# A change to a kernel

A Trainium2 kernel in Tile. Each change is traced through the code before it is run; then its result is given, and at the end why.

## The inputs

From the reference program:

~~~python
D_MODEL = 1024
BATCH = 1
SEQ = 1024
DEPTH = 1
CHUNK = 64
N_PAST_CHUNKS = 8
BAND = (N_PAST_CHUNKS + 1) * CHUNK
ATT_HEADS = 8
ATT_HEAD_DIM = 64
ATT_WIDTH = ATT_HEADS * ATT_HEAD_DIM
MAX_REL = 256
N_REL = 2 * MAX_REL + 1
DN_HEADS = 4
DN_HEAD_DIM = 128
DN_WIDTH = DN_HEADS * DN_HEAD_DIM
CONV_K = 4
D_FF = 4 * D_MODEL
EPS = 1e-6
SPLITS = [ATT_WIDTH, 2 * ATT_WIDTH, 3 * ATT_WIDTH,
          3 * ATT_WIDTH + 3 * DN_WIDTH,
          3 * ATT_WIDTH + 4 * DN_WIDTH,
          3 * ATT_WIDTH + 4 * DN_WIDTH + DN_HEADS]
IN_COLS = 3 * ATT_WIDTH + 4 * DN_WIDTH + 2 * DN_HEADS
kernel_name = "hymba_chunkattn_gdn_hybrid"
_drawn_inputs = setup_inputs
def setup_inputs(seed: int = 0) -> dict:
    key = jax.random.key(seed)
    ks = jax.random.split(key, 16)
    f32 = jnp.float32
    def nrm(k, shape, s):
        return jax.random.normal(k, shape, f32) * s
    x = nrm(ks[0], (BATCH, SEQ, D_MODEL), 1.0)
    mix_norm_gain = 1.0 + nrm(ks[1], (DEPTH, D_MODEL), 0.05)
    w_in = nrm(ks[2], (DEPTH, D_MODEL, IN_COLS), D_MODEL ** -0.5)
    att_q_gain = 1.0 + nrm(ks[3], (DEPTH, ATT_HEAD_DIM), 0.05)
    att_k_gain = 1.0 + nrm(ks[4], (DEPTH, ATT_HEAD_DIM), 0.05)
    rel_bias = nrm(ks[5], (DEPTH, ATT_HEADS, N_REL), 0.2)
    att_out_gain = 1.0 + nrm(ks[6], (DEPTH, ATT_WIDTH), 0.05)
    dn_conv_w = nrm(ks[7], (DEPTH, CONV_K, 3 * DN_WIDTH), CONV_K ** -0.5)
    dn_a_log = jnp.log(jax.random.uniform(ks[8], (DEPTH, DN_HEADS), f32, 1.0, 16.0))
    dt = jnp.exp(jax.random.uniform(ks[9], (DEPTH, DN_HEADS), f32,
                                    float(np.log(1e-3)), float(np.log(1e-1))))
    dn_dt_bias = dt + jnp.log(-jnp.expm1(-dt))
    dn_out_gain = 1.0 + nrm(ks[10], (DEPTH, DN_HEAD_DIM), 0.05)
    w_out = nrm(ks[11], (DEPTH, D_MODEL, D_MODEL), D_MODEL ** -0.5)
    ffn_norm_gain = 1.0 + nrm(ks[12], (DEPTH, D_MODEL), 0.05)
    w_ff1 = nrm(ks[13], (DEPTH, D_MODEL, D_FF), D_MODEL ** -0.5)
    w_ff2 = nrm(ks[14], (DEPTH, D_FF, D_MODEL), D_FF ** -0.5)
    return {"x": x, "mix_norm_gain": mix_norm_gain, "w_in": w_in,
            "att_q_gain": att_q_gain, "att_k_gain": att_k_gain, "rel_bias": rel_bias,
            "att_out_gain": att_out_gain, "dn_conv_w": dn_conv_w, "dn_a_log": dn_a_log,
            "dn_dt_bias": dn_dt_bias, "dn_out_gain": dn_out_gain, "w_out": w_out,
            "ffn_norm_gain": ffn_norm_gain, "w_ff1": w_ff1, "w_ff2": w_ff2}
def setup_inputs(seed=0):
    import zlib
    import numpy as np
    out = dict(_drawn_inputs(seed))
    spreads = {}
    factors = {'dn_out_gain': 2.783, 'att_k_gain': 2.688}
    for name, (base, spread) in spreads.items():
        noise = np.random.default_rng([zlib.crc32(name.encode()), seed]).standard_normal(out[name].shape)
        drawn = base * np.exp(spread * noise) if base else spread * noise
        out[name] = __import__('jax').numpy.asarray(drawn.astype(out[name].dtype))
    for name, factor in factors.items():
        out[name] = (out[name] * factor).astype(out[name].dtype)
    return out
~~~

## The kernel

This version passes the check below. Parts that the changes do not touch are left out, as marked.

~~~python
from contextlib import ExitStack
import concourse.bass as bass
import concourse.tile as tile
from concourse import bass_utils, mybir
from concourse.masks import make_identity
from concourse._compat import with_exitstack
F32 = mybir.dt.float32
F32R = mybir.dt.float32r
AF = mybir.ActivationFunctionType
ALU = mybir.AluOpType
AX = mybir.AxisListType
P = 128
SEQ = 1024
DM = 1024
NKT = DM // P
NT = SEQ // P
TH = 512
TPH = TH // P
ATT_H = 8
ATT_D = 64
MAX_REL = 256
DN_H = 4
CONV_K = 4
DFF = 4 * DM
FB = 512
EPS = 1e-6
NEG = -1.0e30
AQ, AK, AV = 0, 512, 1024
# ... lines 29 to 35 stand in the diff
    ctx: ExitStack,
    tc: tile.TileContext,
    x: bass.AP,
    mix_gain: bass.AP,
    w_in: bass.AP,
    q_gain: bass.AP,
    k_gain: bass.AP,
    bias_win: bass.AP,
    att_gain: bass.AP,
    conv_w: bass.AP,
# ... lines 46 to 53 left out
):
    nc = tc.nc
    PS = bass.MemoryType.PSUM
    cpool = ctx.enter_context(tc.tile_pool(name="cpool", bufs=1))
    wpool = ctx.enter_context(tc.tile_pool(name="wpool", bufs=N_W))
    pages = ctx.enter_context(tc.tile_pool(name="pages", bufs=N_PAGES))
    spool = ctx.enter_context(tc.tile_pool(name="spool", bufs=24))
    dram = ctx.enter_context(tc.tile_pool(name="dram", bufs=1, space=bass.MemoryType.DRAM))
    ps_a = ctx.enter_context(tc.tile_pool(name="ps_a", bufs=3, space=PS))
    ps_t = ctx.enter_context(tc.tile_pool(name="ps_t", bufs=2, space=PS))
    ps_o = ctx.enter_context(tc.tile_pool(name="ps_o", bufs=1, space=PS))
# ... lines 65 to 70 stand in the diff
        return pool.tile([P, 512], F32, tag="bk", name=name)
    def b4(ap):
        return ap.rearrange("p (a b) -> p a b", a=4)
    ident = cpool.tile([P, P], F32, name="ident")
    make_identity(nc, ident)
    tri_u = cpool.tile([P, P], F32, name="tri_u")
    tri_l = cpool.tile([P, P], F32, name="tri_l")
    tri_s = cpool.tile([P, P], F32, name="tri_s")
    ones = cpool.tile([P, P], F32, name="ones")
    nc.gpsimd.memset(ones, 1.0)
    for t, pat, cm, base in ((tri_u, 1, -1, 0), (tri_l, -1, 1, 0), (tri_s, -1, 1, -1)):
# ... lines 82 to 85 left out
    tri_ur = cpool.tile([P, P], F32R, name="tri_ur")
    tri_sr = cpool.tile([P, P], F32R, name="tri_sr")
    nc.vector.tensor_copy(tri_ur, tri_u)
    nc.vector.tensor_copy(tri_sr, tri_s)
    mhalf = cpool.tile([P, 16], F32, name="mhalf")
    nc.gpsimd.memset(mhalf, -0.5)
    def rsqrt(ss, n, scale, eps, name):
        v = small(name + "_v", n)
        nc.gpsimd.tensor_scalar(v, ss, scale, eps, ALU.mult, ALU.add)
# ... lines 95 to 97 left out
        nc.gpsimd.tensor_tensor(t, y, y, ALU.mult)
        nc.gpsimd.tensor_tensor(t, t, v, ALU.mult)
        nc.gpsimd.tensor_scalar(t, t, -0.5, 1.5, ALU.mult, ALU.add)
        r = small(name + "_r", n)
        nc.gpsimd.tensor_tensor(r, y, t, ALU.mult)
        return r
    def split(src, hi, lo, hi_eng, lo_eng):
        if hi_eng is nc.scalar:
            nc.scalar.copy(hi, src)
        else:
            hi_eng.tensor_copy(hi, src)
        lo_eng.tensor_tensor(lo, src, hi.bitcast(F32), ALU.subtract)
    lo_turn = [0]
    def load_w(src, name):
        raw = wpool.tile([P, 512], F32, tag="wr", name=name + "_r", bufs=3)
        nc.sync.dma_start(out=raw, in_=src)
        hi = wpool.tile([P, 512], F32R, tag="wh", name=name + "_h")
        lo = wpool.tile([P, 512], F32R, tag="wl", name=name + "_l")
        lo_turn[0] += 1
        split(raw, hi, lo, nc.scalar, nc.gpsimd if lo_turn[0] % 2 else nc.vector)
        return hi, lo
    def mm3(ps, terms):
        n = 3 * len(terms)
        i = 0
        for (ah, al), (bh, bl) in terms:
            for a, b in ((ah, bh), (ah, bl), (al, bh)):
                nc.tensor.matmul(ps, a, b, start=(i == 0), stop=(i == n - 1))
                i += 1
    def norm_t(xp, gain, dst, col, name):
        ss = small(name + "_ss", 2)
        for j in range(2):
            sq = page(f"{name}_sq{j}")
            nc.scalar.activation(sq, xp[j], AF.Square, accum_out=ss[:, j:j + 1])
        st = small(name + "_st", 1)
        nc.gpsimd.tensor_tensor(st, ss[:, 0:1], ss[:, 1:2], ALU.add)
        r = rsqrt(st, 1, 1.0 / DM, EPS, name)
        for j in range(2):
            xs = page(f"{name}_xs{j}")
            nc.vector.scalar_tensor_tensor(xs, xp[j], r, gain[j], ALU.mult, ALU.mult)
            tp = bank(ps_t, f"{name}_tp{j}")
            for i in range(4):
                nc.tensor.transpose(tp[:, i * P:(i + 1) * P], xs[:, i * P:(i + 1) * P], ident)
            for i in range(4):
                hi, lo = dst[4 * j + i]
# ... lines 142 to 151 stand in the diff
        return t
    mgain = row_gain(mix_gain, "mgain")
    gq = row_load(q_gain, ATT_D, "gq")
    gk = row_load(k_gain, ATT_D, "gk")
    gqk = cpool.tile([P, ATT_D], F32, name="gqk")
    nc.vector.scalar_tensor_tensor(gqk, gq, ATT_D ** -0.5, gk, ALU.mult, ALU.mult)
    again = row_load(att_gain, 512, "again")
    dtb = row_load(dt_bias, DN_H, "dtb")
    nea = row_load(a_log, DN_H, "nea")
    nc.scalar.activation(nea, nea, AF.Exp)
    nc.vector.tensor_scalar(nea, nea, -1.0, None, ALU.mult)
    cw = cpool.tile([P, 12, CONV_K], F32, name="cw")
    nc.sync.dma_start(out=cw, in_=conv_w)
    nc.vector.tensor_scalar(cw, cw, 0.5, None, ALU.mult)
    dng = cpool.tile([P, 1], F32, name="dng")
    nc.sync.dma_start(out=dng, in_=dn_gain)
    tails = cpool.tile([P, 12, 3], F32, name="tails")
    nc.gpsimd.memset(tails, 0.0)
    wab = cpool.tile([P, NKT, 8], F32, name="wab")
# ... lines 171 to 199 stand in the diff
    def proj_T(u, w, ct, name):
        ps = bank(ps_a, name)
        s = slice(ct * P, (ct + 1) * P)
        mm3(ps, [((w[k][0][:, s], w[k][1][:, s]), u[k]) for k in range(NKT)])
        return ps
    def proj_N(u, w, t, name):
        ps = bank(ps_a, name)
# ... lines 207 to 223 stand in the diff
            if hf == 0:
                nc.gpsimd.tensor_copy(tails[:, i, :], raw[:, 512:515])
            y = page(n + "_y")
            nc.vector.tensor_scalar(y, raw[:, 0:512], cw[:, i, 0:1], None, ALU.mult)
# ... lines 228 to 248 stand in the diff
        for t in range(TPH):
            s = slice(t * P, (t + 1) * P)
            for k in range(NKT):
                for i in range(2):
                    nc.tensor.matmul(ps[:, t * 16:(t + 1) * 16], u[k][i][:, s], wab2[:, k, :],
                                     start=(k == 0 and i == 0), stop=(k == NKT - 1 and i == 1))
        pv = ps[:, 0:64].rearrange("p (t c) -> p t c", c=16)
        lo = small(f"ablo{hf}", 16).rearrange("p (t c) -> p t c", c=4)
        hi = small(f"abhi{hf}", 16).rearrange("p (t c) -> p t c", c=4)
        a = small(f"a{hf}", 16)
# ... lines 259 to 261 left out
        nc.scalar.copy(lo, pv[:, :, 8:12])
        nc.vector.tensor_tensor(a3, pv[:, :, 0:4], lo, ALU.add)
        nc.scalar.copy(hi, pv[:, :, 12:16])
        nc.vector.tensor_tensor(b3, pv[:, :, 4:8], hi, ALU.add)
        nc.vector.tensor_tensor(a3, a3, dtb.unsqueeze(1).broadcast_to([P, 4, 4]), ALU.add)
        m = small(f"am{hf}", 16)
        nc.scalar.activation(m, a, AF.Abs)
        nc.scalar.activation(m, m, AF.Exp, scale=-1.0)
        nc.scalar.activation(m, m, AF.Ln, bias=1.0)
        g = small(f"gd{hf}", 16)
        nc.vector.scalar_tensor_tensor(g, a, 0.0, m, ALU.max, ALU.add)
        g3 = g.rearrange("p (t c) -> p t c", c=4)
        nc.vector.tensor_tensor(g3, g3, nea.unsqueeze(1).broadcast_to([P, 4, 4]), ALU.mult)
        beta = cpool.tile([P, 16], F32, name=f"beta{hf}")
        e = small(f"be{hf}", 16)
        nc.scalar.activation(e, b, AF.Exp, scale=-1.0)
        nc.vector.tensor_scalar(e, e, 1.0, None, ALU.add)
        nc.vector.reciprocal(beta, e)
        dps = bank(ps_o, f"dec{hf}")
        for i, m_ in enumerate((tri_u, tri_s, ones)):
            nc.tensor.matmul(dps[:, i * 16:(i + 1) * 16], m_, g, start=True, stop=True)
        edec = cpool.tile([P, 3, 16], F32, name=f"edec{hf}")
        nc.scalar.activation(edec.rearrange("p a b -> p (a b)"), dps[:, 0:48], AF.Exp)
        nbe = cpool.tile([P, 16], F32, name=f"nbe{hf}")
        nc.vector.scalar_tensor_tensor(nbe, beta, -1.0, edec[:, 0, :], ALU.mult, ALU.mult)
        gh = cpool.tile([P, 16], F32R, name=f"gh{hf}")
        gl = cpool.tile([P, 16], F32, name=f"gl{hf}")
# ... lines 289 to 297 stand in the diff
                ps = proj_N(u, w, t, n + "_ps")
                if kind == "v":
                    vs = page(n + "_s")
                    nc.scalar.copy(vs, ps)
                    nc.sync.dma_start(out=v_dr[tt], in_=vs)
                    continue
                sq = page(n + "_sq")
                nc.scalar.activation(sq, ps, AF.Square)
                ss = small(n + "_ss", 8)
                nc.vector.tensor_reduce(ss, sq.rearrange("p (h d) -> p h d", d=ATT_D), AX.X, ALU.add)
                r = rsqrt(ss, 8, 1.0 / ATT_D, EPS, n)
                qn = page(n + "_n")
                q3 = qn.rearrange("p (h d) -> p h d", d=ATT_D)
                nc.vector.tensor_tensor(
                    q3, ps.rearrange("p (h d) -> p h d", d=ATT_D),
                    r.unsqueeze(2).broadcast_to([P, 8, ATT_D]), ALU.mult)
                if kind == "q":
                    nc.gpsimd.tensor_tensor(
                        q3, q3, gqk.unsqueeze(1).broadcast_to([P, 8, ATT_D]), ALU.mult)
                tp = bank(ps_t, n + "_tp")
                for i in range(4):
# ... lines 319 to 345 stand in the diff
                kps = tp
            nr = cpool.tile([P, 8], F32, name=n + "_nr")
            nc.gpsimd.tensor_copy(nr, rsqrt(ssk, 8, 1.0, EPS, n))
# ... lines 349 to 405 stand in the diff
            nc.vector.tensor_tensor(
# ... lines 407 to 421 stand in the diff
                nc.sync.dma_start(
# ... lines 423 to 441 stand in the diff
            nc.tensor.transpose(tp[0:64, h * 64:h * 64 + 64], Y4[0:64, h, 0:64], ident[0:64, 0:64])
        x1 = page(n + "_x1")
# ... lines 444 to 477 stand in the diff
                nc.vector.scalar_tensor_tensor(
# ... lines 479 to 508 stand in the diff
            nc.vector.tensor_reduce(ss, b4(sq), AX.X, ALU.add)
            qs = small(n + "_qs", 4)
            nc.gpsimd.tensor_scalar(qs, pr["nr"][:, 4:8], P ** -0.5, None, ALU.mult)
            q2 = small(n + "_q2", 4)
            nc.gpsimd.tensor_tensor(q2, qs, qs, ALU.mult)
# ... lines 514 to 554 stand in the diff
            w = nk * P
            sums = small(n + "_sum", 16)
            po = bank(ps_o, n + "_o")
            m1 = small(n + "_m1", 8).rearrange("p (e i) -> p e i", e=2)
            nm = small(n + "_nm", 8).rearrange("p (e i) -> p e i", e=2)
            sd = [bank(ps_a, f"{n}_sd{e}") for e in range(2)]
            for pp in range(4):
                ps_ = slice(pp * P, (pp + 1) * P)
                for e in range(2):
                    es = slice(64 * e, 64 * e + 64)
                    nc.tensor.matmul(sd[e][:, ps_], qT[es, ps_], kT[t][es, ps_], start=True, stop=True)
            s2 = [page(f"{n}_s2{e}") for e in range(2)]
            for e in range(2):
                nc.vector.tensor_tensor(s2[e], sd[e], bias2[e], ALU.add)
                nc.vector.tensor_reduce(nm[:, e, :], b4(s2[e]), AX.X, ALU.max, negate=True)
            s1 = {}
            for pp in range(4):
                ps_ = slice(pp * P, (pp + 1) * P)
                if nk:
                    bk = [bank(ps_a, f"{n}_s1{pp}{e}") for e in range(2)]
                    for j in range(nk):
                        for e in range(2):
                            es = slice(64 * e, 64 * e + 64)
                            nc.tensor.matmul(bk[e][:, j * P:(j + 1) * P], qT[es, ps_],
                                             kT[k0 + j][es, ps_], start=True, stop=True)
                    for e in range(2):
                        h = 2 * pp + e
                        sp = page(f"{n}_sp{h}")
                        nc.vector.tensor_tensor_reduce(
                            sp[:, 0:w], bk[e][:, 0:w], bias1[h][:, 512 - w:512],
                            1.0, -3.0e38, ALU.add, ALU.max, m1[:, e, pp:pp + 1])
                        s1[h] = sp
                    nc.vector.scalar_tensor_tensor(nm[:, :, pp], m1[:, :, pp], -1.0, nm[:, :, pp],
                                                   ALU.mult, ALU.min)
                for e in range(2):
                    h = 2 * pp + e
                    nc.scalar.activation(s2[e][:, ps_], s2[e][:, ps_], AF.Exp, bias=nm[:, e, pp:pp + 1],
                                         accum_out=sums[:, 8 + h:9 + h])
                    if nk:
                        nc.scalar.activation(s1[h][:, 0:w], s1[h][:, 0:w], AF.Exp,
                                             bias=nm[:, e, pp:pp + 1], accum_out=sums[:, h:h + 1])
            pd = []
            for e in range(2):
                tp = bank(ps_t, f"{n}_tpd{e}")
                for i in range(4):
                    hs = slice(i * P, (i + 1) * P)
                    nc.tensor.transpose(tp[:, hs], s2[e][:, hs], ident)
                d = page(f"{n}_pd{e}")
                nc.scalar.copy(d, tp)
                pd.append(d)
            for h in range(ATT_H):
                hd = slice(64 * h, 64 * h + 64)
                if nk:
                    tp = bank(ps_t, f"{n}_tps{h}")
                    for j in range(nk):
                        js = slice(j * P, (j + 1) * P)
                        nc.tensor.transpose(tp[:, js], s1[h][:, js], ident)
                    pt = page(f"{n}_pt{h}")
                    nc.vector.tensor_copy(pt[:, 0:w], tp[:, 0:w])
                    for j in range(nk):
                        nc.tensor.matmul(po[:, hd], pt[:, j * P:(j + 1) * P], vt[k0 + j][:, hd],
                                         start=(j == 0), stop=False)
                nc.tensor.matmul(po[:, hd], pd[h % 2][:, (h // 2) * P:(h // 2 + 1) * P], vt[t][:, hd],
                                 start=(nk == 0), stop=True)
            tot = small(n + "_tot", 8)
            if nk:
                nc.vector.tensor_tensor(tot, sums[:, 0:8], sums[:, 8:16], ALU.add)
# ... lines 622 to 624 left out
            o = page(n + "_on")
            nc.vector.tensor_tensor(o.rearrange("p (h d) -> p h d", d=ATT_D),
                                    po.rearrange("p (h d) -> p h d", d=ATT_D),
                                    tot.unsqueeze(2).broadcast_to([P, 8, ATT_D]), ALU.mult)
            sq = page(n + "_osq")
            ss = small(n + "_oss", 1)
            nc.scalar.activation(sq, o, AF.Square, accum_out=ss)
            r = rsqrt(ss, 1, 1.0 / 512, EPS, n)
            on = page(n + "_onn")
            nc.vector.scalar_tensor_tensor(on, o, r, again, ALU.mult, ALU.mult)
# ... lines 635 to 666 stand in the diff
        nb = DFF // FB
        for b in range(nb):
            w1 = [load_w(w_ff1[k * P:(k + 1) * P, b * FB:(b + 1) * FB], f"w1_{b}_{k}")
                  for k in range(NKT)]
            f = [[None] * 4 for _ in range(2)]
            for hf in range(2):
                for ft in range(4):
                    n = f"f{b}{hf}{ft}"
# ... lines 675 to 685 stand in the diff
                w2 = [load_w(w_ff2[b * FB + k * P:b * FB + (k + 1) * P, j * 512:(j + 1) * 512],
                             f"w2_{b}_{j}_{k}") for k in range(4)]
                for t in range(NT):
                    ps = bank(ps_a, f"fo{b}{j}{t}")
                    s = slice((t % 4) * P, (t % 4 + 1) * P)
                    terms = []
                    for k in range(4):
                        hi, lo = f[t // 4][k]
                        terms.append(((hi[:, s], lo[:, s]), w2[k]))
                    mm3(ps, terms)
                    nc.vector.tensor_tensor(hres[t][j], hres[t][j], ps, ALU.add)
                    if b == nb - 1:
                        nc.sync.dma_start(out=out[0, t * P:(t + 1) * P, j * 512:(j + 1) * 512],
                                          in_=hres[t][j])
    def delta_half(hf, u):
        dk = delta_proj(hf, u, DK, 4, "dk")
        dq = delta_proj(hf, u, DQ, 0, "dq")
        ab = ab_proj(hf, u)
        dv = delta_proj(hf, u, DV, 8, "dv")
        gate = gate_proj(hf, u)
        return dk, dq, dv, gate, ab
    def delta_rest(hf, dk, dq, dv, gate, ab):
# ... lines 708 to 722 stand in the diff
        "dn_conv_w", "dn_a_log", "dn_dt_bias", "dn_out_gain", "w_out", "ffn_norm_gain",
        "w_ff1", "w_ff2"]
_OUTS = [((1, 1024, 1024), "float32")]
def _layout(name, a):
    import numpy as np
    if name in ("w_in", "w_out", "w_ff1", "w_ff2"):
        return a[0]
    if name == "rel_bias":
        pos = np.minimum(512 + np.arange(P)[:, None] - np.arange(WIN)[None, :], MAX_REL) + MAX_REL
        return a[0][:, pos]
# ... lines 733 to 737 left out
def kernel(**inputs):
# ... lines 739 to 745 left out
    for name in _INS:
        a = _np.ascontiguousarray(_layout(name, _np.asarray(inputs[name])))
        arrays[f"in_{name}_dram"] = a
        args.append(nc.dram_tensor(f"in_{name}_dram", a.shape, _mybir.dt.from_np(a.dtype), kind="ExternalInput").ap())
    for i, (shape, dtype) in enumerate(_OUTS):
        dt = _mybir.dt.from_np(_np.dtype(dtype))
        args.append(nc.dram_tensor(f"out_{i}_dram", shape, dt, kind="ExternalOutput").ap())
# ... lines 753 to 757 left out
~~~

## The check

Each version is built for the chip and then run in the instruction-level simulator with its race detector on. The run must end, and the outputs must be finite and agree with the reference within bounds. A version can fail by a data race, a semaphore race, a deadlock, NaN or inf, wrong values, a read of memory that it has not written, or a refusal by the build. The simulator fills memory that was never written with NaN and refuses most reads of bytes that still belong to an earlier tile. Tile gives a tile its slot at its first write; tiles of one tag take their slots in the order in which the code first writes them, while other ready work may be reordered; a deadlock over slots is found when the kernel is built.

## Change 1, to the kernel above

~~~diff
--- before.py
+++ after.py
@@ -29,7 +29,7 @@
 DQ, DK, DV = 1536, 2048, 2560
 DG, DAB = 3072, 3584
 WIN = 640
-N_PAGES = 67
+N_PAGES = 46
 N_W = 10
 @with_exitstack
 def hymba_kernel(
@@ -65,6 +65,8 @@
     ps_d = ctx.enter_context(tc.tile_pool(name="ps_d", bufs=2, space=PS))
     def page(name, dt=F32, shape=(P, 512)):
         return pages.tile(list(shape), dt, tag="pg", name=name)
+    def upage(name, dt=F32):
+        return pages.tile([P, 512], dt, tag="u", name=name, bufs=16)
     def small(name, n=16):
         return spool.tile([P, 16], F32, tag="sm", name=name)[:, 0:n]
     def bank(pool, name):
@@ -142,10 +144,14 @@
                 s = slice(i * P, (i + 1) * P)
                 split(tp[:, s], hi[:, col:col + P], lo[:, col:col + P], nc.scalar, nc.vector)
     def row_gain(src, name):
-        g = [page(f"{name}{j}") for j in range(2)]
-        for j in range(2):
-            nc.sync.dma_start(out=g[j], in_=src[:, j * 512:(j + 1) * 512].partition_broadcast(P))
-        return g
+        g = cpool.tile([P, DM], F32, tag="rgain", name=name)
+        nc.sync.dma_start(out=g, in_=src.partition_broadcast(P))
+        return [g[:, 0:512], g[:, 512:1024]]
+    def load_x(t, name):
+        xt = pages.tile([P, DM], F32, tag="x", name=name, bufs=3)
+        with tc.high_priority():
+            nc.sync.dma_start(out=xt, in_=x[0, t * P:(t + 1) * P, :])
+        return [xt[:, 0:512], xt[:, 512:1024]]
     def row_load(src, w, name):
         t = cpool.tile([P, w], F32, name=name)
         nc.sync.dma_start(out=t, in_=src.partition_broadcast(P))
@@ -171,29 +177,19 @@
     nc.sync.dma_start(out=wab, in_=w_in[:, DAB:DAB + 8].rearrange("(k p) c -> p k c", p=P))
     wab2 = cpool.tile([P, NKT, 16], F32R, name="wab2")
     split(wab, wab2[:, :, 0:8], wab2[:, :, 8:16], nc.scalar, nc.vector)
-    xbd = [page(f"xbd{i}").rearrange("p (a b) -> p a b", a=4) for i in range(2)]
-    ybd = [page(f"ybd{i}").rearrange("p (a b) -> p a b", a=4) for i in range(2)]
-    c1 = [page(f"c1{i}").rearrange("p (a b) -> p a b", a=4) for i in range(2)]
-    for t in xbd + ybd + c1:
-        nc.gpsimd.memset(t, 0.0)
     state = [page(f"state{i}").rearrange("p (a b) -> p a b", a=4) for i in range(2)]
     nc.gpsimd.memset(state[0], 0.0)
     q_dr = dram.tile([NT, P, 512], F32, name="q_dr")
     v_dr = dram.tile([NT, P, 512], F32, name="v_dr")
-    a_dr = dram.tile([2, 64, 1024], F32, name="a_dr")
+    k_dr = dram.tile([NT, P, 512], F32, name="k_dr")
+    a_dr = dram.tile([2, 4, P, 512], F32, name="a_dr")
     x_dr = dram.tile([2, 64, 1024], F32, name="x_dr")
     y_dr = dram.tile([2, 64, 1024], F32, name="y_dr")
-    kT = [None] * NT
     mix = [[None, None] for _ in range(NT)]
-    bT = [None] * NT
     def make_u(hf):
-        u = [(page(f"uh{hf}_{k}", F32R), page(f"ul{hf}_{k}", F32R)) for k in range(NKT)]
+        u = [(upage(f"uh{hf}_{k}", F32R), upage(f"ul{hf}_{k}", F32R)) for k in range(NKT)]
         for t in range(TPH):
-            r0 = hf * TH + t * P
-            xp = [page(f"x{hf}{t}{j}") for j in range(2)]
-            for j in range(2):
-                nc.sync.dma_start(out=xp[j], in_=x[0, r0:r0 + P, j * 512:(j + 1) * 512])
-            norm_t(xp, mgain, u, t * P, f"u{hf}{t}")
+            norm_t(load_x(hf * TPH + t, f"x{hf}{t}"), mgain, u, t * P, f"u{hf}{t}")
         return u
     def load_block(col, name):
         return [load_w(w_in[k * P:(k + 1) * P, col:col + 512], f"{name}_{k}") for k in range(NKT)]
@@ -207,17 +203,20 @@
         s = slice(t * P, (t + 1) * P)
         mm3(ps, [((u[k][0][:, s], u[k][1][:, s]), w[k]) for k in range(NKT)])
         return ps
-    def silu2(y, dst, name):
+    def silu2(y, dst, ct, name):
         th = page(name + "_th")
         nc.scalar.activation(th, y, AF.Tanh)
-        nc.vector.scalar_tensor_tensor(dst, th, 1.0, y, ALU.add, ALU.mult)
+        for c in range(4):
+            s = slice(c * P, (c + 1) * P)
+            nc.vector.scalar_tensor_tensor(dst[c][:, ct * P:(ct + 1) * P], th[:, s], 1.0, y[:, s],
+                                           ALU.add, ALU.mult)
     def delta_proj(hf, u, col, base, name):
         w = load_block(col, f"w{name}{hf}")
-        res = []
+        res = [page(f"{name}{hf}c{c}") for c in range(4)]
         for ct in range(4):
             n = f"{name}{hf}{ct}"
             ps = proj_T(u, w, ct, n + "_ps")
-            raw = pages.tile([P, 515], F32, tag="raw", name=n + "_raw", bufs=3)
+            raw = pages.tile([P, 515], F32, tag="raw", name=n + "_raw", bufs=2)
             i = base + ct
             nc.gpsimd.tensor_copy(raw[:, 0:3], tails[:, i, :])
             nc.scalar.copy(raw[:, 3:515], ps)
@@ -228,21 +227,17 @@
             for j in range(1, CONV_K):
                 nc.vector.scalar_tensor_tensor(
                     y, raw[:, j:j + 512], cw[:, i, j:j + 1], y, ALU.mult, ALU.add)
-            d = page(n)
-            silu2(y, d, n)
-            res.append(d)
+            silu2(y, res, ct, n)
         return res
     def gate_proj(hf, u):
         w = load_block(DG, f"wg{hf}")
-        res = []
+        res = [page(f"g{hf}c{c}") for c in range(4)]
         for ct in range(4):
             n = f"g{hf}{ct}"
             ps = proj_T(u, w, ct, n + "_ps")
             y = page(n + "_y")
             nc.scalar.mul(y, ps, 0.5)
-            d = page(n)
-            silu2(y, d, n)
-            res.append(d)
+            silu2(y, res, ct, n)
         return res
     def ab_proj(hf, u):
         ps = bank(ps_o, f"ab{hf}")
@@ -289,9 +284,11 @@
         nc.vector.tensor_copy(gh, g)
         nc.vector.tensor_tensor(gl, g, gh.bitcast(F32), ALU.subtract)
         return dict(beta=beta, edec=edec, nbe=nbe, gh=gh.bitcast(F32), gl=gl)
-    def att_proj(hf, u, order):
+    def att_proj(hf, u, order, keep):
         for col, kind in order:
-            w = load_block(col, f"wa{kind}{hf}")
+            w = keep.pop(kind, None) or load_block(col, f"wa{kind}{hf}")
+            if hf == 0 and kind == order[-1][1]:
+                keep[kind] = w
             for t in range(TPH):
                 tt = hf * TPH + t
                 n = f"a{kind}{tt}"
@@ -319,27 +316,41 @@
                     nc.tensor.transpose(tp[:, i * P:(i + 1) * P], qn[:, i * P:(i + 1) * P], ident)
                 tT = page(n + "_T")
                 nc.scalar.copy(tT, tp)
-                if kind == "q":
-                    nc.sync.dma_start(out=q_dr[tt], in_=tT)
-                else:
-                    kT[tt] = tT
+                nc.sync.dma_start(out=(q_dr if kind == "q" else k_dr)[tt], in_=tT)
     def bc_mask(m):
         return m.unsqueeze(1).broadcast_to([P, 4, P])
     def bc_row(s):
         return s.unsqueeze(2).broadcast_to([P, 4, P])
+    def four(ps, lhs, rhs):
+        for h in range(4):
+            hs = slice(h * P, (h + 1) * P)
+            nc.tensor.matmul(ps[:, hs], lhs(h, hs), rhs(h, hs), start=True, stop=True)
+    def four_t(ps, src):
+        for h in range(4):
+            hs = slice(h * P, (h + 1) * P)
+            nc.tensor.transpose(ps[:, hs], src[:, hs], ident)
+    def decay(n, ab, h4, msk, lhs, eng):
+        g1 = page(n + "g1", F32R)
+        g2 = page(n + "g2", F32R)
+        eng.tensor_tensor(b4(g1), bc_mask(msk), bc_row(ab["gh"][:, h4]), ALU.mult)
+        nc.gpsimd.tensor_tensor(b4(g2), bc_mask(msk), bc_row(ab["gl"][:, h4]), ALU.mult)
+        dp = bank(ps_d, n + "d")
+        nc.tensor.matmul(dp, lhs, g1, start=True, stop=False)
+        nc.tensor.matmul(dp, lhs, g2, start=False, stop=True)
+        L = page(n)
+        nc.scalar.activation(L, dp, AF.Exp)
+        return L
     def delta_prep(hf, dq, dk, ab):
         res = []
         for c in range(4):
             n = f"d{hf}{c}"
-            s = slice(c * P, (c + 1) * P)
             h4 = slice(4 * c, 4 * c + 4)
-            r = {}
+            L = decay(n + "_L", ab, h4, tri_s, tri_ur, nc.vector)
             ssk = small(n + "_ss", 8)
             kps = None
             for i, src in ((1, dq), (0, dk)):
                 tp = bank(ps_t, f"{n}_tp{i}")
-                for h in range(4):
-                    nc.tensor.transpose(tp[:, h * P:(h + 1) * P], src[h][:, s], ident)
+                four_t(tp, src[c])
                 sq = page(f"{n}_sq{i}")
                 nc.scalar.activation(sq, tp, AF.Square)
                 nc.vector.tensor_reduce(ssk[:, 4 * i:4 * i + 4], b4(sq), AX.X, ALU.add)
@@ -349,57 +360,34 @@
             kn = page(n + "_kn")
             nc.vector.tensor_tensor(b4(kn), b4(kps), bc_row(nr[:, 0:4]), ALU.mult)
             tp = bank(ps_t, n + "_tpk")
-            for h in range(4):
-                nc.tensor.transpose(tp[:, h * P:(h + 1) * P], kn[:, h * P:(h + 1) * P], ident)
+            four_t(tp, kn)
             knT = page(n + "_knT")
             nc.scalar.copy(knT, tp)
             ktail = page(n + "_kt")
             nc.gpsimd.tensor_tensor(b4(ktail), b4(kn), bc_row(ab["edec"][:, 1, h4]), ALU.mult)
-            r.update(nr=nr, knT=knT, ktail=ktail)
-            for lab, msk, lhs in (("L", tri_s, tri_ur), ("Lt", tri_u, tri_sr)):
-                g1 = page(f"{n}_{lab}g1", F32R)
-                g2 = page(f"{n}_{lab}g2", F32R)
-                nc.gpsimd.tensor_tensor(b4(g1), bc_mask(msk), bc_row(ab["gh"][:, h4]), ALU.mult)
-                nc.gpsimd.tensor_tensor(b4(g2), bc_mask(msk), bc_row(ab["gl"][:, h4]), ALU.mult)
-                dp = bank(ps_d, f"{n}_{lab}d")
-                nc.tensor.matmul(dp, lhs, g1, start=True, stop=False)
-                nc.tensor.matmul(dp, lhs, g2, start=False, stop=True)
-                L = page(f"{n}_{lab}")
-                nc.scalar.activation(L, dp, AF.Exp)
-                nc.gpsimd.tensor_tensor(
-                    b4(L), b4(L), bc_mask(tri_l if lab == "L" else tri_u), ALU.mult)
-                mp = bank(ps_d, f"{n}_{lab}m")
-                for h in range(4):
-                    hs = slice(h * P, (h + 1) * P)
-                    nc.tensor.matmul(mp[:, hs], knT[:, hs], knT[:, hs] if lab == "L" else dq[h][:, s],
-                                     start=True, stop=True)
-                if lab == "L":
-                    A = page(n + "_A")
-                    for h in range(4):
-                        hs = slice(h * P, (h + 1) * P)
-                        nc.vector.scalar_tensor_tensor(
-                            A[:, hs], mp[:, hs], ab["beta"][:, 4 * c + h:4 * c + h + 1], L[:, hs],
-                            ALU.mult, ALU.mult)
-                    r["A"] = A
-                    for b in range(4):
-                        bs = slice(32 * b, 32 * b + 32)
-                        nc.sync.dma_start(
-                            out=a_dr[hf, 16 * c + 4 * b:16 * c + 4 * b + 4, :].rearrange(
-                                "h (r e) -> r h e", e=32),
-                            in_=b4(A)[bs, :, bs])
-                else:
-                    att = page(n + "_att")
-                    nc.vector.tensor_tensor(att, mp, L, ALU.mult)
-                    r["att"] = att
-            res.append(r)
+            mp = bank(ps_d, n + "_m")
+            four(mp, lambda h, hs: knT[:, hs], lambda h, hs: knT[:, hs])
+            A = page(n + "_A")
+            for h in range(4):
+                hs = slice(h * P, (h + 1) * P)
+                nc.vector.scalar_tensor_tensor(
+                    A[:, hs], mp[:, hs], ab["beta"][:, 4 * c + h:4 * c + h + 1], L[:, hs],
+                    ALU.mult, ALU.mult)
+            nc.sync.dma_start(out=a_dr[hf, c], in_=A)
+            res.append(dict(nr=nr, knT=knT, ktail=ktail))
         return res
     def delta_solve(hf):
-        ad = cpool.tile([64, 32, 32], F32, name="ad", tag="ad")
-        xd = cpool.tile([64, 32, 32], F32, name="xd", tag="xd")
+        ad = pages.tile([64, 32, 32], F32, tag="x", name=f"ad{hf}", bufs=3)
+        xd = pages.tile([64, 32, 32], F32, tag="x", name=f"xd{hf}", bufs=3)
         td = page(f"td{hf}")
-        nc.sync.dma_start(out=ad.rearrange("p r e -> p (r e)"), in_=a_dr[hf])
-        nc.gpsimd.memset(xd, 0.0)
-        nc.gpsimd.memset(xd.rearrange("p r e -> p (r e)")[:, 0:1024:33], 1.0)
+        for c in range(4):
+            for b in range(4):
+                bs = slice(32 * b, 32 * b + 32)
+                p0 = 16 * c + 4 * b
+                nc.sync.dma_start(out=ad[p0:p0 + 4],
+                                  in_=a_dr[hf, c].rearrange("r (h e) -> h r e", h=4)[:, bs, bs])
+        nc.vector.memset(xd, 0.0)
+        nc.vector.memset(xd.rearrange("p r e -> p (r e)")[:, 0:1024:33], 1.0)
         for i in range(31):
             m, w = 31 - i, i + 1
             t3 = td[0:64, 0:m * w].rearrange("p (m w) -> p m w", w=w)
@@ -407,15 +395,17 @@
                 t3,
                 ad[:, i + 1:32, i:i + 1].broadcast_to([64, m, w]),
                 xd[:, i:i + 1, 0:w].broadcast_to([64, m, w]), ALU.mult)
-            nc.vector.tensor_tensor(xd[:, i + 1:32, 0:w], xd[:, i + 1:32, 0:w], t3,
-                                    ALU.subtract)
+            nc.vector.tensor_tensor(xd[:, i + 1:32, 0:w], xd[:, i + 1:32, 0:w], t3, ALU.subtract)
         nc.sync.dma_start(out=x_dr[hf], in_=xd.rearrange("p r e -> p (r e)"))
-        nc.gpsimd.tensor_copy(ad, xd.rearrange("p r e -> p e r"))
+        nc.vector.tensor_copy(ad, xd.rearrange("p r e -> p e r"))
         nc.sync.dma_start(out=y_dr[hf], in_=ad.rearrange("p r e -> p (r e)"))
-    def delta_merge(hf, c, pr):
+    def delta_merge(hf, c):
         n = f"m{hf}{c}"
-        X, Y, C = xbd[c % 2], ybd[c % 2], c1[c % 2]
-        A = b4(pr["A"])
+        Xp, Yp, Cp, Ap = (page(n + k) for k in ("_xb", "_yb", "_cb", "_ab"))
+        X, Y, C = b4(Xp), b4(Yp), b4(Cp)
+        A64 = Ap[64:128, 0:256].rearrange("p (h e) -> p h e", h=4)
+        for t in (Xp, Yp, Cp):
+            nc.gpsimd.memset(t, 0.0)
         for dst, src in ((X, x_dr), (Y, y_dr)):
             for b in range(4):
                 bs = slice(32 * b, 32 * b + 32)
@@ -423,19 +413,18 @@
                     out=dst[bs, :, bs],
                     in_=src[hf, 16 * c + 4 * b:16 * c + 4 * b + 4, :].rearrange(
                         "h (r e) -> r h e", e=32))
-        nc.gpsimd.tensor_copy(C[32:64, :, 0:32], A[32:64, :, 0:32])
-        nc.gpsimd.tensor_copy(C[96:128, :, 64:96], A[96:128, :, 64:96])
+        asrc = a_dr[hf, c].rearrange("r (h e) -> r h e", h=4)
+        for r0, c0 in ((32, 0), (96, 64)):
+            nc.sync.dma_start(out=C[r0:r0 + 32, :, c0:c0 + 32], in_=asrc[r0:r0 + 32, :, c0:c0 + 32])
+        nc.sync.dma_start(out=A64, in_=asrc[64:128, :, 0:64])
         p1 = bank(ps_d, n + "_p1")
-        for h in range(4):
-            nc.tensor.matmul(p1[:, h * P:(h + 1) * P], C[:, h, :], Y[:, h, :], start=True, stop=True)
+        four(p1, lambda h, hs: C[:, h, :], lambda h, hs: Y[:, h, :])
         s1 = page(n + "_s1")
         nc.scalar.copy(s1, p1)
         p2 = bank(ps_d, n + "_p2")
-        for h in range(4):
-            hs = slice(h * P, (h + 1) * P)
-            nc.tensor.matmul(p2[:, hs], X[:, h, :], s1[:, hs], start=True, stop=True)
+        four(p2, lambda h, hs: X[:, h, :], lambda h, hs: s1[:, hs])
         Yf = page(n + "_Y")
-        nc.vector.tensor_tensor(b4(Yf), Y, b4(p2), ALU.subtract)
+        nc.vector.tensor_tensor(Yf, Yp, p2, ALU.subtract)
         Y4 = b4(Yf)
         tp = bank(ps_t, n + "_tp")
         for h in range(4):
@@ -444,34 +433,36 @@
         nc.scalar.copy(x1[0:64, 0:256], tp[0:64, 0:256])
         p3 = bank(ps_d, n + "_p3")
         for h in range(4):
-            nc.tensor.matmul(p3[0:64, h * 64:h * 64 + 64], A[64:128, h, 0:64], Y4[64:128, h, 64:128],
+            nc.tensor.matmul(p3[0:64, h * 64:h * 64 + 64], A64[:, h, :], Y4[64:128, h, 64:128],
                              start=True, stop=True)
-        s3 = page(n + "_s3")
-        nc.scalar.copy(s3[0:64, 0:256], p3[0:64, 0:256])
+        s3 = x1[0:64, 256:512]
+        nc.scalar.copy(s3, p3[0:64, 0:256])
         p4 = bank(ps_d, n + "_p4")
         for h in range(4):
             hs = slice(h * 64, h * 64 + 64)
-            nc.tensor.matmul(p4[0:64, hs], x1[0:64, hs], s3[0:64, hs], start=True, stop=True)
+            nc.tensor.matmul(p4[0:64, hs], x1[0:64, hs], s3[:, hs], start=True, stop=True)
         nc.scalar.mul(Y4[0:64, :, 64:128], p4[0:64, 0:256].rearrange("p (h e) -> p h e", h=4), -1.0)
         return Yf
     def delta_chain(hf, dq, dv, gate, ab, prep):
         for c in range(4):
             n = f"c{hf}{c}"
             tt = hf * 4 + c
-            s = slice(c * P, (c + 1) * P)
             h4 = slice(4 * c, 4 * c + 4)
             pr = prep[c]
-            Y = delta_merge(hf, c, pr)
+            Y = delta_merge(hf, c)
+            Lt = decay(n + "_Lt", ab, h4, tri_u, tri_sr, nc.gpsimd)
+            mp = bank(ps_d, n + "_mt")
+            four(mp, lambda h, hs: pr["knT"][:, hs], lambda h, hs: dq[c][:, hs])
+            att = page(n + "_att")
+            nc.vector.tensor_tensor(att, mp, Lt, ALU.mult)
+            nc.gpsimd.tensor_tensor(b4(att), b4(att), bc_mask(tri_u), ALU.mult)
             tp = bank(ps_t, n + "_tpv")
-            for h in range(4):
-                nc.tensor.transpose(tp[:, h * P:(h + 1) * P], dv[h][:, s], ident)
+            four_t(tp, dv[c])
             vb = page(n + "_vb")
             nc.vector.tensor_tensor(b4(vb), b4(tp), bc_row(ab["beta"][:, h4]), ALU.mult)
             S, S2 = state[tt % 2], state[(tt + 1) % 2]
             pk = bank(ps_d, n + "_pk")
-            for h in range(4):
-                hs = slice(h * P, (h + 1) * P)
-                nc.tensor.matmul(pk[:, hs], pr["knT"][:, hs], S[:, h, :], start=True, stop=True)
+            four(pk, lambda h, hs: pr["knT"][:, hs], lambda h, hs: S[:, h, :])
             rr = page(n + "_r")
             for h in range(4):
                 hs = slice(h * P, (h + 1) * P)
@@ -479,30 +470,22 @@
                     rr[:, hs], pk[:, hs], ab["nbe"][:, 4 * c + h:4 * c + h + 1], vb[:, hs],
                     ALU.mult, ALU.add)
             pvn = bank(ps_d, n + "_pv")
-            for h in range(4):
-                hs = slice(h * P, (h + 1) * P)
-                nc.tensor.matmul(pvn[:, hs], Y[:, hs], rr[:, hs], start=True, stop=True)
+            four(pvn, lambda h, hs: Y[:, hs], lambda h, hs: rr[:, hs])
             vn = page(n + "_vn")
             nc.scalar.copy(vn, pvn)
             pS = bank(ps_d, n + "_pS")
-            for h in range(4):
-                hs = slice(h * P, (h + 1) * P)
-                nc.tensor.matmul(pS[:, hs], pr["ktail"][:, hs], vn[:, hs], start=True, stop=True)
+            four(pS, lambda h, hs: pr["ktail"][:, hs], lambda h, hs: vn[:, hs])
             for h in range(4):
                 nc.vector.scalar_tensor_tensor(
                     S2[:, h, :], S[:, h, :], ab["edec"][:, 2, 4 * c + h:4 * c + h + 1],
                     pS[:, h * P:(h + 1) * P], ALU.mult, ALU.add)
             pq = bank(ps_d, n + "_pq")
-            for h in range(4):
-                nc.tensor.matmul(pq[:, h * P:(h + 1) * P], dq[h][:, s], S[:, h, :], start=True, stop=True)
-            oq = page(n + "_oq")
-            nc.vector.tensor_tensor(b4(oq), b4(pq), bc_row(ab["edec"][:, 0, h4]), ALU.mult)
+            four(pq, lambda h, hs: dq[c][:, hs], lambda h, hs: S[:, h, :])
+            o = page(n + "_o")
+            nc.vector.tensor_tensor(b4(o), b4(pq), bc_row(ab["edec"][:, 0, h4]), ALU.mult)
             po = bank(ps_d, n + "_po")
-            for h in range(4):
-                hs = slice(h * P, (h + 1) * P)
-                nc.tensor.matmul(po[:, hs], pr["att"][:, hs], vn[:, hs], start=True, stop=True)
-            o = page(n + "_o")
-            nc.vector.tensor_tensor(o, oq, po, ALU.add)
+            four(po, lambda h, hs: att[:, hs], lambda h, hs: vn[:, hs])
+            nc.vector.tensor_tensor(o, o, po, ALU.add)
             sq = page(n + "_sq")
             nc.scalar.activation(sq, o, AF.Square)
             ss = small(n + "_ss", 4)
@@ -514,41 +497,39 @@
             nc.gpsimd.tensor_tensor(ss, ss, q2, ALU.mult)
             f = rsqrt(ss, 4, 1.0 / P, EPS, n)
             nc.gpsimd.tensor_tensor(f, f, qs, ALU.mult)
-            on = page(n + "_on")
-            nc.vector.tensor_tensor(b4(on), b4(o), bc_row(f), ALU.mult)
+            nc.vector.tensor_tensor(b4(o), b4(o), bc_row(f), ALU.mult)
             tp = bank(ps_t, n + "_tpo")
-            for h in range(4):
-                nc.tensor.transpose(tp[:, h * P:(h + 1) * P], on[:, h * P:(h + 1) * P], ident)
+            four_t(tp, o)
             bt = page(n + "_bt")
-            for h in range(4):
-                hs = slice(h * P, (h + 1) * P)
-                nc.vector.scalar_tensor_tensor(bt[:, hs], tp[:, hs], dng, gate[h][:, s],
-                                               ALU.mult, ALU.mult)
-            hi = page(n + "_bh", F32R)
-            lo = page(n + "_bl", F32R)
-            split(bt, hi, lo, nc.scalar, nc.gpsimd)
-            mix[tt][1] = (hi, lo)
-    def attention():
+            nc.vector.scalar_tensor_tensor(bt, tp, dng, gate[c], ALU.mult, ALU.mult)
+            mix[tt][1] = bt
+    def attention(after):
+        def bias_page(name, i):
+            b = wpool.tile([P, 512], F32, tag=("wh", "wl")[i % 2], name=name)
+            nc.gpsimd.tensor_copy(b[:, 0:1], after[:, 0:1])
+            return b
         bias1 = []
         for h in range(ATT_H):
-            b = page(f"bias1_{h}")
+            b = bias_page(f"bias1_{h}", h)
             nc.sync.dma_start(out=b, in_=bias_win[h, :, 0:512])
             nc.gpsimd.memset(b[64:128, 0:64], NEG)
             bias1.append(b)
         bias2 = []
         for g in range(2):
-            b = page(f"bias2_{g}")
+            b = bias_page(f"bias2_{g}", g)
             nc.sync.dma_start(out=b4(b), in_=bias_win[g::2, :, 512:640].rearrange("h p c -> p h c"))
             nc.gpsimd.memset(b4(b)[0:64, :, 64:128], NEG)
             bias2.append(b)
-        vt = []
+        kT, vt = [], []
         for t in range(NT):
-            v = page(f"v{t}")
-            nc.sync.dma_start(out=v, in_=v_dr[t])
-            vt.append(v)
+            for lst, src, nm_ in ((kT, k_dr, "k"), (vt, v_dr, "v")):
+                tl = upage(f"{nm_}t{t}")
+                nc.gpsimd.tensor_copy(tl[:, 0:1], after[:, 0:1])
+                nc.sync.dma_start(out=tl, in_=src[t])
+                lst.append(tl)
         for t in range(NT):
             n = f"t{t}"
-            qT = page(n + "_q")
+            qT = pages.tile([P, 512], F32, tag="q", name=n + "_q", bufs=2)
             nc.sync.dma_start(out=qT, in_=q_dr[t])
             k0 = max(0, t - 4)
             nk = t - k0
@@ -635,32 +616,36 @@
             tp = bank(ps_t, n + "_tpo")
             for i in range(4):
                 nc.tensor.transpose(tp[:, i * P:(i + 1) * P], on[:, i * P:(i + 1) * P], ident)
-            hi = page(n + "_ah", F32R)
-            lo = page(n + "_al", F32R)
-            split(tp, hi, lo, nc.scalar, nc.vector)
-            mix[t][0] = (hi, lo)
+            at = page(n + "_at")
+            nc.scalar.copy(at, tp)
+            mix[t][0] = at
     def out_proj():
-        hres = [[page(f"h{t}{j}") for j in range(2)] for t in range(NT)]
-        for t in range(NT):
-            for j in range(2):
-                nc.sync.dma_start(out=hres[t][j], in_=x[0, t * P:(t + 1) * P, j * 512:(j + 1) * 512])
+        hres = [[None, None] for t in range(NT)]
         for j in range(2):
             w = [load_w(w_out[k * P:(k + 1) * P, j * 512:(j + 1) * 512], f"wo{j}_{k}") for k in range(NKT)]
             for t in range(NT):
-                ps = bank(ps_a, f"op{j}{t}")
+                n = f"op{j}{t}"
+                ps = bank(ps_a, n)
                 terms = []
-                for k in (4, 5, 6, 7, 0, 1, 2, 3):
-                    hi, lo = mix[t][k // 4]
-                    s = slice((k % 4) * P, (k % 4 + 1) * P)
-                    terms.append(((hi[:, s], lo[:, s]), w[k]))
+                for g in (1, 0):
+                    hi = page(f"{n}_h{g}", F32R)
+                    lo = page(f"{n}_l{g}", F32R)
+                    split(mix[t][g], hi, lo, nc.scalar, nc.vector)
+                    for k in range(4):
+                        s = slice(k * P, (k + 1) * P)
+                        terms.append(((hi[:, s], lo[:, s]), w[4 * g + k]))
                 mm3(ps, terms)
-                nc.vector.tensor_tensor(hres[t][j], hres[t][j], ps, ALU.add)
+                xt = pages.tile([P, 512], F32, tag="x", name=n + "_x", bufs=3)
+                nc.sync.dma_start(out=xt, in_=x[0, t * P:(t + 1) * P, j * 512:(j + 1) * 512])
+                hres[t][j] = page(f"h{t}{j}")
+                nc.vector.tensor_tensor(hres[t][j], ps, xt, ALU.add)
         return hres
     def ffn(hres):
         fgain = row_gain(ffn_gain, "fgain")
         u2 = []
         for hf in range(2):
-            u = [(page(f"vh{hf}_{k}", F32R), page(f"vl{hf}_{k}", F32R)) for k in range(NKT)]
+            mk = page if hf else upage
+            u = [(mk(f"vh{hf}_{k}", F32R), mk(f"vl{hf}_{k}", F32R)) for k in range(NKT)]
             for t in range(TPH):
                 norm_t(hres[hf * TPH + t], fgain, u, t * P, f"v{hf}{t}")
             u2.append(u)
@@ -675,11 +660,17 @@
                     ps = bank(ps_a, n + "_ps")
                     s = slice(ft * P, (ft + 1) * P)
                     mm3(ps, [((w1[k][0][:, s], w1[k][1][:, s]), u2[hf][k]) for k in range(NKT)])
-                    r = page(n + "_r")
+                    r = pages.tile([P, 512], F32, tag="raw", name=n + "_r", bufs=2)
                     nc.scalar.activation(r, ps, AF.Relu)
                     nc.gpsimd.tensor_tensor(r, r, r, ALU.mult)
-                    hi = page(n + "_h", F32R)
-                    lo = page(n + "_l", F32R)
+                    if hf and ft == 3:
+                        hi, lo = (pages.tile([P, 512], F32R, tag="q", name=n + k, bufs=2)
+                                  for k in ("_h", "_l"))
+                    elif hf and ft:
+                        hl = pages.tile([P, 1024], F32R, tag="x", name=n + "_hl", bufs=3)
+                        hi, lo = hl[:, 0:512], hl[:, 512:1024]
+                    else:
+                        hi, lo = page(n + "_h", F32R), page(n + "_l", F32R)
                     split(r, hi, lo, nc.scalar, nc.vector)
                     f[hf][ft] = (hi, lo)
             for j in range(2):
@@ -708,15 +699,16 @@
         prep = delta_prep(hf, dq, dk, ab)
         delta_solve(hf)
         delta_chain(hf, dq, dv, gate, ab, prep)
+    keep = {}
     u = make_u(0)
     d0 = delta_half(0, u)
     delta_rest(0, *d0)
-    att_proj(0, u, ((AK, "k"), (AQ, "q"), (AV, "v")))
+    att_proj(0, u, ((AK, "k"), (AQ, "q"), (AV, "v")), keep)
     u = make_u(1)
-    att_proj(1, u, ((AV, "v"), (AK, "k"), (AQ, "q")))
+    att_proj(1, u, ((AV, "v"), (AK, "k"), (AQ, "q")), keep)
     d1 = delta_half(1, u)
     delta_rest(1, *d1)
-    attention()
+    attention(d1[3][3])
     hres = out_proj()
     ffn(hres)
 _INS = ["x", "mix_norm_gain", "w_in", "att_q_gain", "att_k_gain", "rel_bias", "att_out_gain",
~~~

### Trace

1. The diff, hunk by hunk.
   - `N_PAGES` 67 → 46; new tags "u" (16 bufs), "x" (3 × 4096 B), "q" (2); "raw" 3 → 2.
   - `row_gain` becomes one cpool tile, tag "rgain"; `load_x` loads into "x".
   - The permanent `xbd/ybd/c1` pages go; `k_dr` is added; `a_dr` becomes [2,4,P,512].
   - `silu2`, `delta_proj` and `gate_proj` store by chunk instead of by head.
   - `att_proj` gets `keep` and sends k to DRAM.
   - `four`, `four_t` and `decay` are new. `delta_prep` drops the `tri_l` mask, and the Lt/att part moves to `delta_chain`.
   - `delta_solve` loads `ad` in 16 DMAs; `delta_merge` takes its blocks from `a_dr`.
   - `attention(after)` puts biases in "wh"/"wl" and k, v in "u".
   - `out_proj` splits late; `ffn` spreads pages over "u", "x", "q" and "raw".

2. Space, in bytes per partition.
   - pages: 46·2048 = 94208; u 32768; x 12288; raw 2·2080 = 4160; q 4096. Sum 147520.
   - wpool: 6144 + 40960 = 47104. spool: 1536.
   - cpool: seven 512 B squares 3584; mhalf 64; rgain 4096; gq, gk, gqk 768; again 2048; small loads about 1144; beta, edec, nbe, gh, gl 896; nr 256. Sum about 12856.
   - Total is about 209016, against about 208 KiB = 212992 usable (the Trainium skill's SBUF page).
   - The old layout: 137216 + 6240 + 47104 + 1536 + about 16952 (with `ad`, `xd`, without rgain) = 209048. The new one is about 32 B smaller, so it fits.

3. Do 46 "pg" slots suffice at each first write?
   - First half: `state[0]` 1, dk, dq, dv, gate 16, giving 17. Prep adds knT and ktail per chunk (8), plus about 8 temporaries: 33. After prep dk is dead: 21.
   - Chain: `_xb, _yb, _cb, _ab, _s1, _Y, _x1`, then g1, g2, Lt, att, vb, rr, vn, o. Even if 15 were held together, 21 + 15 + state[1] + up to 4 mix = 41.
   - Second half: state 2, mix 4, projections 16: 22; prep at most 22 + 16 = 38. Chain c=0: 2 + 4 + 12 + 8 = 26 plus 15 = 41. At c=3 mix grows by 3, but dq, dv, knT, ktail and gates of old chunks are dead.
   - Attention t=7: mix 8 + 7, s2 2, s1 8, pd 2, pt and output temporaries about 4: 31.
   - No point needs a slot whose release lies later in the code.

4. out_proj and ffn slots.
   - out_proj, j=0, t=7: mix 16, h 7, hi/lo 4, new h 1: 28. For j=1 each trip kills two mix pages and makes one h.
   - ffn: `mk = page if hf else upage`, so hf=0 takes 16 "u" (kT and vt dead) and hf=1 takes 16 pages. hres 16 + 16 = 32, plus four norm temporaries = 36.
   - Block b: hf=0 takes 8 pages; hf=1 ft=0 takes 2: 42 ≤ 46. ft=1,2 take one "x" tile each (2 of 3); ft=3 takes both "q" slots; r takes "raw". The next block's tiles wait on the previous block's `mm3`, which precedes them in code. This closes.

5. Other tags.
   - "u": uh/ul 16 of 16. u(1) first writes follow the last reads in `att_proj(0)`. Then 8 kT + 8 vt = 16, after `gate_proj(1)`.
   - "x": `ad`, `xd` 2 of 3; `load_x` one at a time. High priority moves a load forward but not past the order of first writes within the tag.
   - "wh"/"wl": `keep["v"]` holds 8 of 10 across `make_u(1)`, which loads no weights, and `att_proj(1)` starts with "v" and pops it. The list is truthy, so `or` does not reload. Biases: h even 4 + g=0 make 5 "wh"; 5 "wl" likewise. out_proj loads follow the last bias read.
   - "rgain", one slot: `fgain` waits for the last read of `mgain` in `make_u(1)`.

6. Layout by chunk. `silu2` writes `dst[c][:, ct*P:(ct+1)*P]` from `y[:, s]` with s = chunk c. For c=0, ct=0..3 fill columns 0..511, so every page is complete. `four_t(tp, src[c])` transposes head h at column block h, equal to old `src[h][:, s]`. `dq[c][:, hs]` and `gate[c]` match likewise; tp in `_tpo` is also [channel, head·token].

7. Does dropping the `tri_l` mask put wrong or infinite numbers anywhere?
   - dp[m,n] = sum over k of tri_u[k,m]·tri_s[k,n]·g[k], that is n < k ≤ m. For m ≤ n the sum is empty, so L = exp(0) = 1: finite.
   - A above the diagonal is now nonzero. Readers: `ad[:, i+1:32, i:i+1]`, rows above i only (i=0: 1..31; i=15: 16..31; i=30: row 31). Merge takes rows 32:64 × cols 0:32, 96:128 × 64:96, 64:128 × 0:64, all below the diagonal.
   - Closed. For Lt, `bc_mask(tri_u)` multiplies `att` instead of L; mp and Lt are finite, so the product is the same.

8. `delta_solve` load. Source view h r e, `[:, bs, bs]` is [4,32,32], destination `ad[p0:p0+4]`, p0 = 16c+4b. First p0 = 0; c=1, b=2 gives 24; last 60, ending at partition 64. This equals the old row 16c+4b+h. The destination partition steps in dim 0 only; the head step is on the DRAM side. The last dim is 32 contiguous floats. `a_dr[hf, c]` is fully written by four head slices of `A`, and Tile orders the DRAM read behind that DMA through the tile's access history.

9. `delta_merge`. Xp, Yp and Cp are memset whole, then their blocks arrive by DMA, ordered as write after write. `Ap` is not memset; is an unwritten byte read? `A64` is `Ap[64:128, 0:256]`, filled by `asrc[64:128, :, 0:64]` = 64×4×64, and only `A64[:, h, :]` is read. Both p3 operands sit on partitions 64:128. `s3 = x1[0:64, 256:512]` is copied before p4; x1's left half is written from tp. `Yf` is written whole before its corner is replaced.

10. Engines. `decay` on vector has both SBUF inputs starting at partition 0, so the Trainium skill's two-quadrant hang does not arise. g1 and g2 are written as F32R for F32R matmuls. The gpsimd operations added (att mask, one-column copies) touch SBUF only. `four` fills one 2 KiB bank with closed single-matmul groups, so a later `start` clearing bits loses nothing. dp's two matmuls form one group in a bank of its own. ps_d has 2 banks; each bank is evacuated before the second next is asked for.

11. `attention(d1[3][3])`: d1 is (dk, dq, dv, gate, ab), so this is gate[3], written and kept alive by these reads. The copy writes column 0 and the following DMA rewrites the whole tile, so the borrowed value does not survive. k_dr is filled for tt 0..7 by both `att_proj` calls before the loads.

12. `out_proj` and the ffn split. w index `4*g + k` with g = 1, 0 keeps order 4..7, 0..3; hres = ps + xt has the residual tile loaded first. In `hl[:, 0:512]` and `[:, 512:1024]`, the low part is computed from `hi.bitcast(F32)` after the scalar copy, within one tracked tile. The generators yield exactly two and four tiles.

13. Weighing. Slot counts peak at 42 of 46, space does not grow, and indices agree. The riskiest new access is the read of the unmasked `A` through `a_dr`; `ad[:, i+1:32, i:i+1]` and the below-diagonal blocks close it. What remains is DRAM tracking through rearranged views and the tight slot order. The forecast is a pass.

Verdict before the run: it passes the check (chance of passing: 84 in 100).

### Result

The version passed the check.

## Why change 1 passed

A near version deadlocked:

~~~text
DeadlockException: Deadlock detected!
Tile f013_h_8494 (needed by I-8496, InstTensorCopy from kernel.py::108) is waiting for a slot of tag 'pg' of pool 'pages' (bufs=46); all of that tag's slots are held by f000_h_8270, f000_l_8271, f001_h_8302, f001_l_8303, f002_h_8334, f002_l_8335, f003_h_8366, f003_l_8367, f010_h_8398, f010_l_8399, f011_h_8430, f011_l_8431, f012_h_8462, f012_l_8463, h00_7179, h01_7523, h10_7216, h11_7560, h20_7253, h21_7597, h30_7290, h31_7634, h40_7327, h41_7671, h50_7364, h51_7708, h60_7401, h61_7745, h70_7438, h71_7782, vh1_0_7990, vh1_1_7992, vh1_2_7994, vh1_3_7996, vh1_4_7998, vh1_5_8000, vh1_6_8002, vh1_7 [cut]
[cut]
~~~

From that version to this one:

~~~diff
--- before.py
+++ after.py
@@ -664,6 +664,12 @@
                     nc.scalar.activation(r, ps, AF.Relu)
                     nc.gpsimd.tensor_tensor(r, r, r, ALU.mult)
-                    hi = page(n + "_h", F32R)
-                    lo = page(n + "_l", F32R)
+                    if hf and ft == 3:
+                        hi, lo = (pages.tile([P, 512], F32R, tag="q", name=n + k, bufs=2)
+                                  for k in ("_h", "_l"))
+                    elif hf and ft:
+                        hl = pages.tile([P, 1024], F32R, tag="x", name=n + "_hl", bufs=3)
+                        hi, lo = hl[:, 0:512], hl[:, 512:1024]
+                    else:
+                        hi, lo = page(n + "_h", F32R), page(n + "_l", F32R)
                     split(r, hi, lo, nc.scalar, nc.vector)
                     f[hf][ft] = (hi, lo)
~~~

The tightest place is the `ffn` block, where the "pg" tag has 46 slots. Sixteen `hres` pages and the sixteen `vh1_`/`vl1_` pages live through every block; the first half's `u` sits in "u" through `mk = page if hf else upage`. All of `f` must live until the `mm3` calls over `w2`, so it cannot be recycled while it is being built.

In the near version every hi and every lo of `f` was a page of its own, two for each of the eight pairs: 16 + 16 + 16 = 48. Its message fits that count: the seven pairs `f000` to `f012` hold 14 slots, and with 32 others that makes 46 when `f013_h` asks. The list is cut, but the names printed agree. No slot can be released: the `mm3` calls over `w2` for t = 4..7 read `f013` itself, the last readers of the first half's `f` stand behind them for the three `ps_a` banks, and `hres` and the `vh1_`/`vl1_` pages are read again in later blocks.

The differing lines move the second half's later pairs. `elif hf and ft:` puts ft = 1 and 2 in one 1024-wide "x" tile each (2 of 3 slots). `if hf and ft == 3:` uses both "q" slots. Ten `f` pages remain: 32 + 10 = 42 of 46. By then `load_x`, `ad`, `xd`, `xt` and `qT` have had their last use.

The rule, that tiles live together must not exceed their tag's slots, comes from the message. The build found the near version's deadlock, so it gave no program to run.

On a chip. No chip run of this version is shown, and a pass in the simulator leaves that open.

The trace in hindsight. Step 4 decided it: it counts 32 long-lived pages plus ten for `f`, "42 ≤ 46", and places the rest in "x" and "q". Recounts agree: 147520 B for the pages pool, about 209016 B in total against about 209048 B before, and 41 as the bound in the chains. Step 7 takes the triangle shapes partly from left-out lines that finish the masks. Step 3's "about 8 temporaries" and "15" are estimates, not exact counts. Step 13 calls the unmasked `A` the riskiest access, while the near version broke on slots, a place step 4 had already closed. The pass settles, for the simulator, the doubts over DRAM tracking through rearranged views and over slot order.

To carry over. When a change lowers a tag's slot count, add up the tiles of that tag that must live together in each phase, above all tiles collected in a list and read only after the whole list is built, and check that tiles moved to other tags fit those tags' slots as well.
